# A change to a kernel

A Trainium2 kernel in raw Bass. Each change is traced through the code before it is run; then its result is given, and at the end why.

## The inputs

From the reference program:

~~~python
D_MODEL = 1024
BATCH = 1
SEQ = 256
DEPTH = 2
HEAD_DIM = 64
ROT_DIM = HEAD_DIM // 4
ROPE_THETA = 500000.0
NORM_EPS = 1e-6
NEG_INF = -1e30
MOBA_HEADS = 8
MOBA_BLOCK = 256
MOBA_TOPK = 3
MOBA_Q_CHUNK = 32
NSA_HEADS = 8
NSA_KV_HEADS = 2
NSA_GROUP = NSA_HEADS // NSA_KV_HEADS
NSA_CMP_LEN = 32
NSA_CMP_STRIDE = 16
NSA_CMP_HIDDEN = 256
NSA_SEL_BLOCK = 64
NSA_SEL_TOPK = 16
NSA_WINDOW = 512
NSA_Q_CHUNK = 32
NSA_FORCE = 1e4
DIFF_HEADS = 8
DIFF_QK_DIM = HEAD_DIM
DIFF_V_DIM = 2 * HEAD_DIM
DIFF_Q_CHUNK = 128
FFN_HIDDEN = -(-8 * D_MODEL // (3 * 256)) * 256
MOBA_W = MOBA_HEADS * HEAD_DIM
NSA_Q_W = NSA_HEADS * HEAD_DIM
NSA_KV_W = 3 * 2 * NSA_KV_HEADS * HEAD_DIM
NSA_GATE_W = 3 * NSA_HEADS
SPARSE_IN = 3 * MOBA_W + NSA_Q_W + NSA_KV_W + NSA_GATE_W
SPARSE_SPLITS = [MOBA_W, 2 * MOBA_W, 3 * MOBA_W, 3 * MOBA_W + NSA_Q_W, 3 * MOBA_W + NSA_Q_W + NSA_KV_W]
SPARSE_OUT = MOBA_W + NSA_Q_W
DIFF_OUT = DIFF_HEADS * DIFF_V_DIM
GRID_W = 64
CTX_LEN = 256
def setup_inputs(seed=0):
    out = dict(first_inputs(seed))
    for name, value in second_inputs(seed + 1).items():
        if name != "x":
            out[name + "_2"] = value
    return out
def setup_inputs(seed=0):
    import zlib
    import numpy as np
    out = dict(_drawn_inputs(seed))
    spreads = {}
    factors = {'attn_norm': 4.057,
     'moba_q_norm': 8.0,
     'moba_k_norm': 8.0,
     'nsa_q_norm': 8.0,
     'nsa_k_norm': 8.0,
     'nsa_cmp_pos': 7.296,
     'diff_q_norm': 8.0,
     'diff_k_norm': 8.0,
     'diff_out_norm': 5.885,
     'ctx_2': 4.216,
     'norm_g_2': 4.592,
     'pool_scale_2': 8.0,
     'attn_q_g_2': 28.529,
     'attn_k_g_2': 27.093,
     'final_g_2': 8.243}
    for name, (base, spread) in spreads.items():
        noise = np.random.default_rng([zlib.crc32(name.encode()), seed]).standard_normal(out[name].shape)
        drawn = base * np.exp(spread * noise) if base else spread * noise
        out[name] = __import__('jax').numpy.asarray(drawn.astype(out[name].dtype))
    for name, factor in factors.items():
        out[name] = (out[name] * factor).astype(out[name].dtype)
    return out
~~~

## The kernel

This version passes the check below. Parts that the changes do not touch are left out, as marked.

~~~python
from contextlib import ExitStack
import numpy as np
import concourse.bass as bass
from concourse import mybir
F32 = mybir.dt.float32
F32R = mybir.dt.float32r
BF16 = mybir.dt.bfloat16
I32 = mybir.dt.int32
ALU = mybir.AluOpType
ACT = mybir.ActivationFunctionType
AX = mybir.AxisListType.X
P = 128
D = 1024
S = 256
TT = S // P
KT = D // P
# ... lines 17 to 25 left out
LAM_INIT = 0.8 - 0.6 * float(np.exp(-0.3 * 1))
POOL_WINDOWS = (2, 4, 8, 16)
CONST_COLS = {}
_at = 0
for _name, _n in (("ident", 128), ("causal", 256), ("cmp_neg", 32), ("cmp_ok", 32), ("ax_cos", 128), ("ax_sin", 128),
                  ("inv_freq", 8), ("sel0", 128), ("sel1", 128), ("spread", 128), ("headmask", 512)):
# ... lines 32 to 37 stand in the diff
        a, b = CONST_COLS[name]
        c[:, a:b] = value.reshape(P, b - a)
    i = np.arange(P)
    put("ident", np.eye(P, dtype=np.float32))
    causal = np.where(i[None, :] <= i[:, None], 0.0, NEG).astype(np.float32)
    put("causal", np.stack([causal[64 * a + i % 64] for a in range(2)], 1))
    neg = np.full((P, 2, 16), NEG, np.float32)
    ok = np.zeros((P, 2, 16), np.float32)
    for t in range(TT):
        valid = (np.arange(NCMP) * 16 + 31)[None, :] <= (t * P + i)[:, None]
        neg[:, t, :NCMP] = np.where(valid, 0.0, NEG)
# ... lines 49 to 52 left out
    inv = (np.float32(10000.0) ** (-np.arange(0, half, 2, dtype=np.float32) / np.float32(half))).astype(np.float32)
    tok = (np.arange(TT)[None, :] * P + i[:, None])
    ang = np.stack([(tok // 64).astype(np.float32)[..., None] * inv, (tok % 64).astype(np.float32)[..., None] * inv], 2)
    put("ax_cos", np.cos(ang.astype(np.float64)).astype(np.float32))
    put("ax_sin", np.sin(ang.astype(np.float64)).astype(np.float32))
    rot = HD // 4
    invf = (np.float32(1.0) / (np.float32(500000.0) ** (np.arange(0, rot, 2, dtype=np.float32) / np.float32(rot)))).astype(np.float32)
    put("inv_freq", np.tile(invf, (P, 1)))
    put("sel0", np.tile((i % 32 == 0).astype(np.float32)[:, None], (1, P)))
    put("sel1", np.tile((i % 32 == 1).astype(np.float32)[:, None], (1, P)))
    spread = np.zeros((P, P), np.float32)
# ... lines 64 to 66 left out
    hm = np.zeros((P, 8, 64), np.float32)
    for h in range(8):
        hm[h * 16:h * 16 + NCMP, h] = 1.0
    put("headmask", hm)
    pool = np.zeros((4, S, S), np.float32)
    for g, w in enumerate(POOL_WINDOWS):
        for t in range(S):
# ... lines 74 to 80 stand in the diff
          nsa_cmp_w1, nsa_cmp_w2, diff_w_in, diff_w_out, diff_q_norm, diff_k_norm, diff_lambda,
          diff_out_norm, c_2, ctx_2, c_ctx_2, ada_w_2, ada_b_2, norm_g_2, mlp_w1_2, mlp_w2_2,
          pool_w_2, pool_scale_2, attn_w_qkv_2, attn_w_o_2, attn_q_g_2, attn_k_g_2, final_g_2,
          consts, pool_mats, out):
    stack = ExitStack()
    with stack:
        def sb(name, shape, dt=F32):
            return stack.enter_context(nc.sbuf_tensor(name, shape, dt))
        sems = {}
        def sem(name):
            if name not in sems:
                sems[name] = stack.enter_context(nc.semaphore(name))
            return sems[name]
        res = sb("res", [P, 2, TT, D])
        hT = sb("hT", [P, 2, KT, S], F32R)
        hT_hi, hT_lo = hT[:, 0], hT[:, 1]
        act_hi = sb("act_hi", [P, 2, 2 * S], F32R)
        act_lo = sb("act_lo", [P, 2, 2 * S], F32R)
        work = sb("work", [P, 16384])
        wraw = sb("wraw", [P, 4, 2048])
        whi = sb("whi", [P, 2, 2048], F32R)
        wlo = sb("wlo", [P, 2, 2048], F32R)
        ring = sb("ring", [P, 2, 2048])
        modrow = sb("modrow", [P, 6, 256])
        gate_b = sb("gate_b", [P, D])
# ... lines 106 to 110 left out
        cpad = sb("cpad", [P, 2, KT, 32])
        modT = sb("modT", [P, 4, 2, 2, 2, KT])
        modA = sb("modA", [P, 4, 2, 2, KT])
# ... lines 114 to 141 left out
        ps = stack.enter_context(nc.psum_tensor("ps", [P, 8, 512], F32))
# ... lines 143 to 145 left out
        def wk(a, n):
            return work[:, a:a + n]
        ident = const("ident")
        D_BANKS = (4, 5, 6, 2)
# ... lines 150 to 152 left out
        TO_ROWS, TO_HIDDEN = (6, 0, 1, 3), (6, 3, 2, 4)
# ... lines 154 to 162 left out
        xn = wk(12288, 2048).rearrange("p (t n) -> p t n", t=TT)
# ... lines 164 to 218 left out
        def unit_source(s_, i):
            kind = s_["kind"]
            if kind in ("row", "down"):
                at = 2 * i
# ... lines 223 to 225 left out
            if kind == "pair":
                at = (i // 2) * 256
                return s_["srcs"][i % 2][:, :, at:at + 256]
            at = i * 256
# ... lines 230 to 242 left out
        tile0_done, quarter_done = sem("tile0_done"), sem("quarter_done")
        raw_full = [sem(f"raw_full{j}") for j in range(4)]
        hi_ready, lo_ready, unit_done = sem("hi_ready"), sem("lo_ready"), sem("unit_done")
# ... lines 246 to 299 left out
        def ring_dma(eng, r):
# ... lines 301 to 312 left out
            at = v * D
# ... lines 314 to 318 left out
        PANEL_KIND = ["rows"] * 3 + ["res", "res"] + ["rows"] * 3 + ["res", "res"] + ["res"] * 4 + ["rows"] * 3 + ["res", "res"]
        act_emptied, dve_emptied = sem("act_emptied"), sem("dve_emptied")
        act_count, dve_count = [0], [0]
# ... lines 322 to 328 left out
        NORMS = [(0, 0, 0), (0, 0, 1), (0, 1, 0), (0, 1, 1), (0, 2, 0), (0, 2, 1), (1, 2, 0), (1, 2, 1),
                 (1, 3, 0), (0, 3, 0), (0, 3, 1)]
        RESIDUALS_BEFORE = [0, 1, 2, 3, 4, 5, 6, 7, 8, 8, 9, 10]
        GATES = [(0, 0, 0), (0, 0, 1), (1, 0, 0), (1, 0, 1), (2, 0, 0), (2, 0, 1), (2, 1, 0), (2, 1, 1), (3, 0, 0), (3, 0, 1)]
        res_panels = [n for n, k_ in enumerate(PANEL_KIND) if k_ == "res"]
        ROW_PANELS = [n for n, k_ in enumerate(PANEL_KIND) if k_ == "rows"]
        HT_STEPS = (0, 1, 2, 4, 6)
        T_BANKS = [TO_HIDDEN if n in (1, 3, 5, 7, 10) else TO_ROWS for n in range(len(NORMS))]
# ... lines 337 to 381 left out
        def heads_of(layer, n):
            if layer == 0:
# ... lines 384 to 390 left out
                at = 14384 if n == 1 else 7728
# ... lines 392 to 403 left out
        def _(sp):
# ... lines 405 to 415 left out
            sp.dma_start(res[:, 0, :, :], x[0].rearrange("(t p) n -> p t n", p=P)).then_inc(xl, 16)
# ... lines 417 to 449 left out
            for s_ in segs:
# ... lines 451 to 453 left out
                for i in range(s_["count"]):
# ... lines 455 to 462 left out
                    if s_["name"] == "up0" and i == 7:
                        sp.dma_start(res[:, 1, :, :], ctx_2[0].rearrange("(t p) n -> p t n", p=P)).then_inc(sem("ctx_landed"), 16)
            sp.dma_start(final_g, final_g_2.rearrange("(a n) -> a n", a=1).to_broadcast([P, D])).then_inc(sem("final_landed"), 16)
            for t in range(TT):
                for h in range(2):
                    cols = slice(512 * h, 512 * h + 512)
                    sp.wait_ge(sem("out_ready"), 2 * t + h + 1)
                    sp.dma_start(out[0, t * P:(t + 1) * P, cols], xn[:, t, cols]).then_inc(sem("stored"), 16)
            sp.wait_ge(sem("stored"), 32 * TT)
        @block.scalar
        def _(act):
# ... lines 474 to 479 left out
            gate_no = [0]
# ... lines 481 to 493 left out
            def bias(l):
                for strm in range(2 if l >= 2 else 1):
                    act.dma_start(modrow[strm:P:32, :, :], adab[l].rearrange("a (v j n) -> (a j) v n", v=6, j=4)).then_inc(bias_landed, 16)
            def bias_last(slots):
                for strm in range(2):
                    for v, w in slots:
                        act.dma_start(modrow[strm:P:32, v:w, :], adab[3][:, v * D:w * D].rearrange("a (v j n) -> (a j) v n", v=w - v, j=4)).then_inc(bias_landed, 16)
            def split_weights(s_, i):
# ... lines 502 to 505 left out
                if s_["kind"] == "down":
                    act.wait_ge(hid_done, hid_base[s_["name"][4:]] + i + 1)
                    at = 512 * i
                    nc.scalar.activation(act_hi[:, u % 2, :], hid[:, at:at + 512], ACT.Copy)
                w = unit_width(s_)
                for h in range(2):
                    part = slice(h * w // 2, (h + 1) * w // 2)
                    nc.scalar.activation(whi[:, u % 2, part], raw_view(u)[:, part], ACT.Copy).then_inc(hi_ready, 1)
# ... lines 514 to 517 left out
            def hidden_out(s_, i):
# ... lines 519 to 526 left out
                else:
# ... lines 528 to 531 left out
                    at = 512 * i
                    nc.scalar.activation(hid[:, at:at + 512], hbuf[:, b, :], ACT.Square).then_inc(hid_done, 1)
# ... lines 534 to 550 left out
            def square_heads(layer, n):
                views, _, sq, _, panel = heads_of(layer, n)
                act.wait_ge(act_emptied, act_count[panel + 1])
                act.wait_ge(dve_emptied, dve_count[panel + 1])
# ... lines 555 to 570 left out
            def panel_rows(rows, col, width):
                act.wait_ge(tile0_done, ROW_PANELS.index(panel_no[0]) + 1)
                for h in range(2):
                    w = min(512, width - 512 * h)
                    nc.scalar.activation(rows[:, 0, col + 512 * h:col + 512 * h + w], ps[:, D_BANKS[h], 0:w], ACT.Copy).then_inc(act_emptied, 1)
            def next_panel():
                panel_no[0] += 1
            def norm_rows():
                n = norm_no[0]
                norm_no[0] += 1
                strm = NORMS[n][0] if n < len(NORMS) else 0
# ... lines 582 to 586 left out
                for t in range(TT):
                    for h in range(2):
                        if n > 0:
                            act.wait_ge(sem("res_ready"), 4 * RESIDUALS_BEFORE[n] - 3 + 2 * t + h)
# ... lines 591 to 597 left out
                if n < len(NORMS):
                    act.wait_ge(sem("root_inverse"), n + 1)
                    for h in range(2):
                        cols = slice(512 * h, 512 * h + 512)
                        nc.scalar.activation(xn[:, 1, cols], res[:, strm, 1, cols], ACT.Copy, scale=rstat[:, 1:2]).then_inc(sem("xn_act"), 1)
            def root_table():
                nc.scalar.activation(mark[0:1, 2:3], mark[0:1, 3:4], ACT.Sqrt)
            def norm_columns(blocks=(1, 3)):
                n = norm_no[0] - 1
                strm, l, f = NORMS[n]
                for b in blocks:
# ... lines 609 to 618 left out
                    nc.scalar.activation(hT_hi[:, 2 * b:2 * b + 2, :], full[:, 2 * b:2 * b + 2, :], ACT.Copy).then_inc(sem("hT_hi_act"), 1)
# ... lines 620 to 624 left out
            def gate():
                e = gate_no[0]
                gate_no[0] += 1
                if e > 0:
                    act.wait_ge(dve_emptied, dve_count[res_panels[e - 1] + 1])
                for h in range(2):
                    act.wait_ge(gate_psum, 2 * e + h + 1)
                    nc.scalar.activation(gate_b[:, 512 * h:512 * h + 512], ps[:, D_BANKS[h], :], ACT.Copy).then_inc(gate_copied, 1)
# ... lines 633 to 679 left out
            def out_turn(stage):
                for b in range(4):
                    act.wait_ge(sem(f"out_turned{stage}"), b + 1)
                    nc.scalar.activation(hT_hi[:, 2 * b:2 * b + 2, :], ps[:, H_BANKS[b], :].rearrange("p (k n) -> p k n", k=2), ACT.Copy).then_inc(sem(f"out_hi{stage}"), 1)
# ... lines 684 to 740 left out
            def split_half(u, h):
                act.wait_ge(*raw_landed(u))
                act.wait_ge(unit_done, u - 1)
                part = slice(h * 1024, (h + 1) * 1024)
                nc.scalar.activation(whi[:, u % 2, part], raw_view(u)[:, part], ACT.Copy).then_inc(hi_ready, 1)
            def compression(i):
# ... lines 747 to 749 left out
                if i in (3, 4, 6, 7):
                    n = (3, 4, 6, 7).index(i)
# ... lines 752 to 784 left out
            norm(spread_gate=True)
            bias(2)
            held_split("out1")
            stream("up1")
            stream("down1", hold_last=True)
# ... lines 790 to 796 stand in the diff
                    held_split("down1")
                    ring_fill(74)
                    bias_last(((0, 2), (3, 5)))
                else:
                    held_split("down20")
                    ring_fill(80)
                gate_no[0] += 1
# ... lines 804 to 839 left out
        def _(dve):
# ... lines 841 to 845 left out
            gate_no = [0]
# ... lines 847 to 850 left out
            def vector_out(g):
# ... lines 852 to 857 left out
                at = v * 256
                m = modrow[:, :, :].rearrange("p v n -> p (v n)")[:, at:at + 256]
                nc.vector.tensor_tensor(m, ps[:, ADA_BANK, 0:256], m, ALU.add).then_inc(mod_rows, 1)
# ... lines 861 to 866 left out
            def first_columns(h):
# ... lines 868 to 871 left out
                nc.vector.tensor_tensor(rows, ps[lo:hi, ADA_BANK, :], rows, ALU.add).then_inc(mod_rows, 1)
# ... lines 873 to 877 left out
                done, at = (first_half, mod_ready)[h], 4 * h
                nc.vector.scalar_tensor_tensor(out=modA[:, 0, 0, 0, at:at + 4], in0=modT[:, 0, 0, 0, 1, at:at + 4], scalar=1.0,
                                               in1=paramT[:, at:at + 4], op0=ALU.add, op1=ALU.mult).then_inc(done, 1)
                dve.wait_ge(done, 1)
            def columns(l, f):
# ... lines 883 to 890 left out
                for strm in range(2 if l >= 2 else 1):
                    ins = nc.vector.scalar_tensor_tensor(out=modA[:, l, strm, f, :], in0=modT[:, l, strm, f, 1, :], scalar=1.0,
                                                         in1=paramT[:, g:g + 8], op0=ALU.add, op1=ALU.mult)
                ins.then_inc(mod_ready, 1)
                dve.wait_ge(mod_ready, 2 * l + f + 1)
            def split_weights(s_, i):
                u = s_["base"] + i
                dve.wait_ge(hi_ready, 2 * u + 1)
                if s_["kind"] == "down":
                    at = 512 * i
                    nc.vector.tensor_tensor(act_lo[:, u % 2, :], hid[:, at:at + 512], act_hi[:, u % 2, :].bitcast(F32), ALU.subtract)
                w = unit_width(s_)
                for h in range(2):
                    part = slice(h * w // 2, (h + 1) * w // 2)
                    if h == 1:
                        dve.wait_ge(hi_ready, 2 * u + 2)
                    nc.vector.tensor_tensor(wlo[:, u % 2, part], raw_view(u)[:, part], whi[:, u % 2, part].bitcast(F32), ALU.subtract).then_inc(lo_ready, 1)
# ... lines 908 to 911 left out
            def hidden_out(s_, i):
# ... lines 913 to 925 left out
                nc.vector.tensor_reduce(dst.rearrange("p (f n) -> p f n", f=2), hidden_banks(i), AX, ALU.add).then_inc(hid_sum, 1)
# ... lines 927 to 955 left out
            def panel_rows(rows, col, width):
                dve.wait_ge(unit_done, panel_end[panel_no[0]])
                panel_no[0] += 1
                for h in range(2):
                    w = min(512, width - 512 * h)
                    nc.vector.tensor_copy(rows[:, 1, col + 512 * h:col + 512 * h + w], ps[:, D_BANKS[2 + h], 0:w]).then_inc(dve_emptied, 1)
# ... lines 962 to 968 stand in the diff
                if GATES[e][0] == 2 and GATES[e][2] == 0:
                    dve.wait_ge(sem("pool_gate"), 2 * (GATES[e][1] + 1))
                else:
                    dve.wait_ge(gate_copied, 2 * sum(1 for g in GATES[:e + 1] if not (g[0] == 2 and g[2] == 0)))
                tmp = xn
                if norm_no[0] > 0:
                    dve.wait_ge(sem("hT_ready"), len(HT_STEPS) * norm_no[0])
# ... lines 976 to 985 stand in the diff
                dve.wait_ge(sem("res_ready"), 4 * gate_no[0])
            def rsqrt(n):
                x, y, z = stat[:, 0:n], rstat[:, 0:n], nwt[:, 0:n]
                link(nc.vector.tensor_scalar(nwt_i[:, 0:n], stat[:, 0:n].bitcast(I32), 1, None, ALU.logical_shift_right))
                link(nc.vector.tensor_scalar(rstat[:, 0:n].bitcast(I32), nwt_i[:, 0:n], -1.0, float(0x5F3759DF), ALU.mult, ALU.add))
                nc.vector.tensor_scalar(x, x, -0.5, None, ALU.mult)
                for _ in range(3):
                    link(nc.vector.tensor_tensor(z, y, y, ALU.mult))
                    link(nc.vector.tensor_tensor(z, z, x, ALU.mult))
                    link(nc.vector.scalar_tensor_tensor(out=y, in0=z, scalar=1.5, in1=y, op0=ALU.add, op1=ALU.mult))
            def norm_rows():
                n = norm_no[0]
                norm_no[0] += 1
                strm = NORMS[n][0] if n < len(NORMS) else 0
                for t in range(TT):
                    dve.wait_ge(sem("squares"), 4 * n + 2 * t + 2)
                    a, b = sums[:, n % 2, t, 0:1], sums[:, n % 2, t, 1:2]
                    ins = nc.vector.scalar_tensor_tensor(out=stat[:, t:t + 1], in0=a, scalar=EPS, in1=b, op0=ALU.add, op1=ALU.add)
# ... lines 1004 to 1010 left out
                nc.vector.scalar_tensor_tensor(out=y, in0=z, scalar=1.5, in1=y, op0=ALU.add, op1=ALU.mult).then_inc(sem("root_inverse"), 1)
                dve.wait_ge(sem("root_inverse"), n + 1)
                if n < len(NORMS):
                    for h in range(2):
                        cols = slice(512 * h, 512 * h + 512)
                        nc.vector.tensor_scalar(xn[:, 0, cols], res[:, strm, 0, cols], rstat[:, 0:1], None, ALU.mult).then_inc(sem("xn_ready"), 1)
            def norm_columns(blocks=(0, 1)):
                n = norm_no[0] - 1
                strm, l, f = NORMS[n]
                if n in PLAIN:
                    s_ = (n - 4) // 2
                    dve.wait_ge(sem("pool_landed"), 32 * (s_ + 1))
                    for h in range(2):
                        dve.wait_ge(gate_psum, 2 * (4 + 2 * s_) + h + 1)
                        nc.vector.tensor_tensor(gate_b[:, 512 * h:512 * h + 512], ps[:, D_BANKS[h], :], wk(2048 + 512 * h, 512), ALU.mult).then_inc(sem("pool_gate"), 1)
                def modulated(k):
                    src = ps[:, T_BANKS[n][k // 2], (k % 2) * S:(k % 2 + 1) * S]
                    if n in PLAIN:
                        return nc.vector.tensor_scalar(full[:, k, :], src, modA[:, l, strm, f, k:k + 1], None, ALU.mult)
                    return nc.vector.tensor_scalar(full[:, k, :], src, modA[:, l, strm, f, k:k + 1], modT[:, l, strm, f, 0, k:k + 1], ALU.mult, ALU.add)
                def low(ks):
                    nc.vector.tensor_tensor(hT_lo[:, ks, :], full[:, ks, :], hT_hi[:, ks, :].bitcast(F32), ALU.subtract).then_inc(sem("hT_ready"), 1)
                if 0 in blocks:
                    dve.wait_ge(sem("xT_psum"), 4 * n + 1)
                    for k in (0, 1):
                        link(modulated(k))
                        link(nc.vector.tensor_copy(hT_hi[:, k:k + 1, :], full[:, k:k + 1, :]))
                        low(slice(k, k + 1))
                    dve.wait_ge(sem("hT_hi_act"), 2 * n + 1)
                    low(slice(2, 4))
                if 1 in blocks:
# ... lines 1042 to 1044 left out
                    link(nc.vector.tensor_copy(hT_hi[:, 4:6, :], full[:, 4:6, :]))
                    low(slice(4, 6))
                    dve.wait_ge(sem("hT_hi_act"), 2 * n + 2)
                    low(slice(6, 8))
# ... lines 1049 to 1051 left out
            def head_norm(layer, h, parts):
# ... lines 1053 to 1063 left out
                for part in parts:
                    if part == 0:
                        dve.wait_ge(head_squares, TT * (HEADS.index((layer, h)) + 1))
# ... lines 1067 to 1097 left out
            def attention(stage, beside=None, between=None):
# ... lines 1099 to 1126 left out
                def take(i):
                    dve.wait_ge(a.pv, i + 1)
                    if stage == 0:
# ... lines 1130 to 1150 left out
                        tmp = hbuf[:, 0, 0:256].rearrange("p (m t d) -> p m t d", m=2, t=TT)
# ... lines 1152 to 1184 left out
            def out_turn(stage):
                for b in range(4):
                    dve.wait_ge(sem(f"out_hi{stage}"), b + 1)
                    nc.vector.tensor_tensor(hT_lo[:, 2 * b:2 * b + 2, :], ps[:, H_BANKS[b], :].rearrange("p (k n) -> p k n", k=2),
                                            hT_hi[:, 2 * b:2 * b + 2, :].bitcast(F32), ALU.subtract).then_inc(sem(f"out_lo{stage}"), 1)
# ... lines 1190 to 1287 left out
            def split_half(u, h):
                dve.wait_ge(hi_ready, 2 * u + 1 + h)
                part = slice(h * 1024, (h + 1) * 1024)
                nc.vector.tensor_tensor(wlo[:, u % 2, part], raw_view(u)[:, part], whi[:, u % 2, part].bitcast(F32), ALU.subtract).then_inc(lo_ready, 1)
# ... lines 1292 to 1363 left out
            nc.vector.tensor_reduce(lam_s[:, 0:2], lt, AX, ALU.add).then_inc(sem("lam_sum"), 1)
# ... lines 1365 to 1455 left out
        def _(pe):
            mm = nc.tensor.matmul
# ... lines 1458 to 1460 left out
            gate_no = [0]
            bank7 = [None]
            gate_out = [None]
            BY_K = [(t, h, kk) for kk in range(2) for t in range(TT) for h in range(2)]
            BY_TILE = [(t, h, kk) for t in range(TT) for kk in range(2) for h in range(2)]
            LAST_BANK_LATER = [(t, h, kk) for kk in range(2) for t, h in ((0, 0), (0, 1), (1, 0))] + [(1, 1, 0), (1, 1, 1)]
            BY_QUARTER = [(t, h, kk) for t in range(TT) for h in range(2) for kk in range(2)]
            fed = [None]
            def fed_wait(k):
                if fed[0] is not None and k in fed[0][2]:
                    pe.wait_ge(fed[0][0], fed[0][1] + fed[0][2].index(k) + 1)
# ... lines 1472 to 1492 left out
            def first_vectors(h):
                if h == 1:
                    pe.wait_ge(first_half, 1)
                for v in range(2):
                    for half in range(2):
                        r = 4 * h + 2 * v + half
                        ring_wait(pe, r)
                        for kk in range(4):
                            kt = 4 * half + kk
                            for cc in range(2):
                                c_ = 2 * h + cc
                                ins = mm(ps[32 * c_:32 * c_ + 32, ADA_BANK, 256 * v:256 * v + 256], cpad[:, 0, kt, :],
                                         ring_view(r)[:, kk * 512 + 256 * cc:kk * 512 + 256 * (cc + 1)], start=(kt == 0), stop=(kt == KT - 1))
                        ins.then_inc(ring_used, 1)
            def first_columns(h):
                pe.wait_ge(mod_rows, h + 1)
                lo, hi = 64 * h, 64 * h + 64
                for w in range(2):
                    for q in range(2):
                        at = (2 * w + q) * 64
                        ins = nc.tensor.transpose(ps[:, ADA_BANK, at:at + 64], modrow[lo:hi, w, q * P:(q + 1) * P], ident[lo:hi, lo:hi])
# ... lines 1514 to 1526 left out
            def three(dst, s_hi, s_lo, m_hi, m_lo, start, stop, skip=False):
                mm(dst, s_hi, m_hi, start=start, stop=False, skip_group_check=skip)
                mm(dst, s_hi, m_lo, start=False, stop=False, skip_group_check=skip)
                return mm(dst, s_lo, m_hi, start=False, stop=stop, skip_group_check=skip)
            def emptied(n, t):
# ... lines 1532 to 1535 left out
                if t == 0:
                    if act_count[n]:
                        pe.wait_ge(act_emptied, act_count[n])
                    if PANEL_KIND[n - 1] == "res":
                        pe.wait_ge(dve_emptied, dve_count[n])
                elif dve_count[n]:
                    pe.wait_ge(dve_emptied, dve_count[n])
            def vector_units(g, first, last):
                for j in range(first, last):
                    vector_unit(g, j)
            def row_segment(name, ada=False, beside=None):
# ... lines 1547 to 1550 left out
                for i in range(4):
# ... lines 1552 to 1556 left out
                    res_kind = PANEL_KIND[n] == "res"
                    for t, h, kk in BY_TILE if i == 0 or i == 3 and not res_kind else BY_QUARTER if i == 3 else BY_K:
                        k = 2 * i + kk
                        if t == 0 and h == 0:
                            fed_wait(k)
                            unit_wait(u, kk)
                        if k == 0 and h == 0:
# ... lines 1564 to 1575 stand in the diff
                u = s_["base"] + i
                unit_wait(u, 0)
                if i >= 3:
                    pe.wait_ge(hid_sum, sum_base[s_["name"][2:]] + i - 2)
                if i == 1:
                    pe.wait_ge(*gate_out[0])
                for f, k in [(f, k) for k in range(KT) for f in range(2)] if i == 0 else [(f, k) for f in range(2) for k in range(KT)]:
                    if f == 0 and i == 0:
                        fed_wait(k)
                    if f == 0 and k == KT // 2:
                        unit_wait(u, 1)
                    c0 = k * 256 + f * P
                    bank = HIDDEN_BANKS[i % 3] + f
                    mm(ps[:, bank, :], whi[:, u % 2, c0:c0 + P], hT[:, :, k, :], start=(k == 0), stop=False, skip_group_check=True)
                    ins = mm(ps[:, bank, 0:S], wlo[:, u % 2, c0:c0 + P], hT_hi[:, k, :], start=False, stop=(k == KT - 1), skip_group_check=True)
# ... lines 1591 to 1599 left out
            def down_segment(name, beside=None):
# ... lines 1601 to 1604 left out
                    emptied(n0, t)
                tag = s_["name"][4:]
                summed = sum_base[tag] + by_name["up" + tag]["count"]
                pe.wait_ge(hid_sum, summed - 2)
# ... lines 1609 to 1615 stand in the diff
                            pe.wait_ge(hid_sum, summed - 1)
                        c0 = kk * 1024 + 512 * h
# ... lines 1618 to 1625 stand in the diff
                    unit(i)
                    if 0 <= i - off < 4 * many:
                        vector_unit(first + (i - off) // 4, (i - off) % 4)
                    if beside is not None:
                        beside(i)
            def norm():
                n = norm_no[0]
                norm_no[0] += 1
# ... lines 1634 to 1640 stand in the diff
                        pe.wait_ge(sem("xn_ready"), 2 * n + 1 + b // 2)
                        pe.wait_ge(sem("xn_act"), 2 * n + 1 + b // 2)
                    if b == 3 and T_BANKS[n] is TO_HIDDEN:
                        pe.wait_ge(*gate_out[0])
# ... lines 1645 to 1652 stand in the diff
                fed[0] = (sem("hT_ready"), len(HT_STEPS) * n, HT_STEPS)
            def idle_products(bank, many):
                for _ in range(many):
                    mm(ps[:, bank, :], half_r[:, 0:P], causal_r[:, :, :, :].rearrange("p h b n -> p (h b n)"), start=True, stop=True, skip_group_check=True)
            def gate():
                l, strm, f = GATES[gate_no[0]]
                e = gate_no[0]
                gate_no[0] += 1
# ... lines 1661 to 1666 left out
                for h in range(2):
                    for c_ in range(2):
                        j = 2 * h + c_
                        sl = const("sel1" if strm else "sel0")
                        if c_:
                            pe.wait_ge(sem("gate_half"), gate_no[0] * 2 - 1 + h)
                        ins = mm(ps[:, D_BANKS[h], 256 * c_:256 * (c_ + 1)], sl[32 * j:32 * j + 32, :], modrow[32 * j:32 * j + 32, 2 + 3 * f, :],
                                 start=True, stop=True)
                        ins.then_inc(gate_psum if c_ else sem("gate_half"), 1)
                if pooled:
                    gate_out[0] = (sem("pool_gate"), 2 * strm + 2)
                else:
                    gate_out[0] = (gate_copied, 2 * sum(1 for g in GATES[:e + 1] if not (g[0] == 2 and g[2] == 0)))
            def turns(stage, first=0, last=None):
                groups = q_groups(stage)
                last = len(groups) if last is None else last
                for g in range(first, last):
# ... lines 1684 to 1687 left out
                    elif stage == 0 and g == 3:
                        pe.wait_ge(dve_emptied, dve_count[3])
# ... lines 1690 to 1696 left out
            def attention(stage, beside=None):
# ... lines 1698 to 1710 left out
                def scores(i):
                    if i >= 2:
                        pe.wait_ge(a.exps, i - 1)
                    if stage == 3:
                        for m in range(2):
                            bank = 2 * (i % 2) + m
                            ins = mm(ps[:, bank, :], qt3[:, i, m * P:(m + 1) * P], kt3[:, i // 2, :], start=True, stop=True)
                    else:
                        for half in range(2):
                            for m in range(2):
                                lo, hi = HD * m, HD * m + HD
                                bank = 2 * (i % 2) + m
                                mm(ps[:, bank, 0:256], half_r[lo:hi, HD - HD * half:3 * HD - HD * half], causal_r[lo:hi, half, :, :].rearrange("p b n -> p (b n)"),
                                   start=(half == 0), stop=False, skip_group_check=True)
# ... lines 1725 to 1825 left out
            def compression(i):
# ... lines 1827 to 1840 left out
                if i == 2:
                    pe.wait_ge(sem("cmp_kv_sb"), 1)
                    for g in range(2):
                        four = vcr[0:NCMP, g * HD:(g + 1) * HD].rearrange("p (r d) -> p r d", r=1).to_broadcast([NCMP, 4, HD])
                        ins = mm(ps[:, LINK_BANK, 4 * g * HD:4 * (g + 1) * HD].rearrange("p (r d) -> p r d", r=4), const("spread")[0:NCMP, :], four, start=True, stop=True)
                    ins.then_inc(sem("cmp_vrep"), 1)
                if i == 3:
                    pe.wait_ge(sem("cmp_vbd"), 1)
                    for t in range(TT):
                        for pair in range(4):
                            at = 128 * t + 32 * pair
                            ins = mm(ps[:, LINK_BANK, at:at + 32], qt0[:, 8 + pair, t * P:(t + 1) * P], kcs[:, pair // 2, :, :].rearrange("p m n -> p (m n)"),
# ... lines 1853 to 1859 left out
                if i in (9, 11):
# ... lines 1861 to 1865 left out
                    mm(ps[:, LINK_BANK, :], cmp_T[:, t, :], vbd, start=True, stop=True).then_inc(sem("cmp_pv"), 1)
# ... lines 1867 to 1897 left out
            for strm in range(2):
                if strm == 0:
# ... lines 1900 to 1905 left out
                s_ = by_name[f"pool{strm}"]
# ... lines 1907 to 1910 left out
                for t in range(TT):
                    emptied(n, t)
                    for g in range(4):
                        for kk in range(2):
                            k = 2 * g + kk
                            if t == 0:
# ... lines 1917 to 1923 stand in the diff
                    vector_units(18, 0, 2)
                else:
                    vector_units(19, 2, 4)
                gate()
                norm()
                up_segment(f"up2{strm}")
                if strm == 1:
                    columns(3, 0, 20)
                down_segment(f"down2{strm}")
# ... lines 1933 to 1958 left out
def kernel(**inputs):
# ... lines 1960 to 1965 left out
    consts, pool_mats = shape_constants()
    for name, a in [(n, _np.ascontiguousarray(inputs[n])) for n in _INS] + [("consts", consts), ("pool_mats", pool_mats)]:
        arrays[f"in_{name}_dram"] = a
        args.append(nc.dram_tensor(f"in_{name}_dram", a.shape, _mybir.dt.from_np(a.dtype), kind="ExternalInput").ap())
    args.append(nc.dram_tensor("out_0_dram", (1, S, D), F32, kind="ExternalOutput").ap())
# ... lines 1971 to 1973 left out
~~~

## The check

Each version is built for the chip and then run in the instruction-level simulator with its race detector on. The run must end, and the outputs must be finite and agree with the reference within bounds. A version can fail by a data race, a semaphore race, a deadlock, NaN or inf, wrong values, a read of memory that it has not written, or a refusal by the build. The simulator fills memory that was never written with NaN and refuses most reads of bytes that still belong to an earlier tile.

## Change 1, to the kernel above

~~~diff
--- before.py
+++ after.py
@@ -32,6 +32,8 @@
     CONST_COLS[_name] = (_at, _at + _n)
     _at += _n
 NCONST = _at
+POOL_BAND = P + max(POOL_WINDOWS) // 2
+POOL_COL = (0, S - POOL_BAND)
 def shape_constants():
     c = np.zeros((P, NCONST), np.float32)
     def put(name, value):
@@ -74,7 +76,9 @@
             lo, hi = max(t - w // 2, 0), min(t + w - w // 2, S)
             pool[g, lo:hi, t] += np.float32(1.0) / np.float32(hi - lo)
             pool[g, t, t] -= 1.0
-    pool = pool.reshape(4, TT, P, S).transpose(2, 0, 1, 3).reshape(P, 4 * TT * S)
+    pool = pool.reshape(4, TT, P, S)
+    pool = np.stack([pool[:, t, :, POOL_COL[t]:POOL_COL[t] + POOL_BAND] for t in range(TT)], axis=1)
+    pool = pool.transpose(2, 0, 1, 3).reshape(P, 4 * TT * POOL_BAND)
     return c, np.ascontiguousarray(pool)
 def build(nc, x, c, positions, ada_w, ada_b, attn_norm, ffn_norm, ffn_w_gate, ffn_w_up, ffn_w_down,
           sp_w_in, sp_w_out, moba_q_norm, moba_k_norm, nsa_q_norm, nsa_k_norm, nsa_cmp_pos,
@@ -790,7 +794,7 @@
             next_panel()
             for s_ in range(2):
                 act.wait_ge(unit_done, panel_end[9 if s_ == 0 else 11])
-                act.dma_start(wk(0, 2048), pool_mats).then_inc(sem("pool_landed"), 16)
+                act.dma_start(wk(0, 4 * TT * POOL_BAND), pool_mats).then_inc(sem("pool_landed"), 16)
                 act.dma_start(wk(2048, D), pool_scale_2[0:1].to_broadcast([P, D])).then_inc(sem("pool_landed"), 16)
                 norm()
                 if s_ == 0:
@@ -962,7 +966,7 @@
             def residual(strm):
                 n = panel_no[0]
                 panel_no[0] += 1
-                quarters = 3 * res_panels.index(n)
+                quarters = 4 * res_panels.index(n)
                 dve.wait_ge(quarter_done, quarters + 1)
                 e = gate_no[0]
                 gate_no[0] += 1
@@ -976,10 +980,19 @@
                 for t in range(TT):
                     for h in range(2):
                         q, cols = 2 * t + h, slice(512 * h, 512 * h + 512)
+                        if q:
+                            dve.wait_ge(quarter_done, quarters + q + 1)
                         if q == 3:
+                            left, right = slice(512, 768), slice(768, 1024)
+                            nc.vector.tensor_tensor(tmp[:, t, left], ps[:, D_BANKS[q], 0:256], gate_b[:, left], ALU.mult).then_inc(sem("res_left"), 1)
+                            dve.wait_ge(sem("res_left"), 2 * gate_no[0] - 1)
+                            nc.vector.tensor_tensor(res[:, strm, t, left], res[:, strm, t, left], tmp[:, t, left], ALU.add).then_inc(sem("res_left"), 1)
                             dve.wait_ge(unit_done, panel_end[n])
-                        elif q:
-                            dve.wait_ge(quarter_done, quarters + q + 1)
+                            nc.vector.tensor_tensor(tmp[:, t, right], ps[:, D_BANKS[q], 256:512], gate_b[:, right], ALU.mult).then_inc(dve_emptied, 1)
+                            dve.wait_ge(dve_emptied, dve_count[n] + q + 1)
+                            dve.wait_ge(sem("res_left"), 2 * gate_no[0])
+                            nc.vector.tensor_tensor(res[:, strm, t, right], res[:, strm, t, right], tmp[:, t, right], ALU.add).then_inc(sem("res_ready"), 1)
+                            continue
                         nc.vector.tensor_tensor(tmp[:, t, cols], ps[:, D_BANKS[q], :], gate_b[:, cols], ALU.mult).then_inc(dve_emptied, 1)
                         dve.wait_ge(dve_emptied, dve_count[n] + q + 1)
                         nc.vector.tensor_tensor(res[:, strm, t, cols], res[:, strm, t, cols], tmp[:, t, cols], ALU.add).then_inc(sem("res_ready"), 1)
@@ -1564,12 +1577,22 @@
                             emptied(n, t)
                         wd = min(512, w - 512 * h)
                         c0 = kk * w + 512 * h
+                        if res_kind and i == 3 and (t, h) == (1, 1):
+                            continue
                         ins = three(ps[:, D_BANKS[2 * t + h], 0:wd], hT_hi[:, k, t * P:(t + 1) * P], hT_lo[:, k, t * P:(t + 1) * P],
                                     whi[:, u % 2, c0:c0 + wd], wlo[:, u % 2, c0:c0 + wd], k == 0, k == KT - 1)
                         if k == KT - 1 and res_kind and (t, h) != (1, 1):
                             ins.then_inc(quarter_done, 1)
                         if k == KT - 1 and not res_kind and (t, h) == (0, 1):
                             ins.then_inc(tile0_done, 1)
+                    if res_kind and i == 3:
+                        for c_ in range(2):
+                            for kk in range(2):
+                                k, c0 = 2 * i + kk, kk * w + 512 + 256 * c_
+                                ins = three(ps[:, D_BANKS[3], 256 * c_:256 * c_ + 256], hT_hi[:, k, P:2 * P], hT_lo[:, k, P:2 * P],
+                                            whi[:, u % 2, c0:c0 + 256], wlo[:, u % 2, c0:c0 + 256], False, k == KT - 1, True)
+                            if c_ == 0:
+                                ins.then_inc(quarter_done, 1)
                     ins.then_inc(unit_done, 1)
                 fed[0] = None
             def hidden_unit(s_, i):
@@ -1609,7 +1632,7 @@
                 def unit(i):
                     u = s_["base"] + i
                     last = i == s_["count"] - 1
-                    for t, h, kk in BY_QUARTER if last else LAST_BANK_LATER if i == 0 else BY_K:
+                    for t, h, kk in BY_QUARTER[:6] if last else LAST_BANK_LATER if i == 0 else BY_K:
                         if t == 0 and h == 0:
                             unit_wait(u, kk)
                         if i == 0 and (t, h, kk) == (1, 1, 0):
@@ -1618,8 +1641,16 @@
                         a0 = kk * S + t * P
                         ins = three(ps[:, D_BANKS[2 * t + h], :], act_hi[:, u % 2, a0:a0 + P], act_lo[:, u % 2, a0:a0 + P],
                                     whi[:, u % 2, c0:c0 + 512], wlo[:, u % 2, c0:c0 + 512], i == 0 and kk == 0, last and kk == 1, True)
-                        if last and kk == 1 and (t, h) != (1, 1):
+                        if last and kk == 1:
                             ins.then_inc(quarter_done, 1)
+                    if last:
+                        for c_ in range(2):
+                            for kk in range(2):
+                                c0, a0 = kk * 1024 + 512 + 256 * c_, kk * S + P
+                                ins = three(ps[:, D_BANKS[3], 256 * c_:256 * c_ + 256], act_hi[:, u % 2, a0:a0 + P], act_lo[:, u % 2, a0:a0 + P],
+                                            whi[:, u % 2, c0:c0 + 256], wlo[:, u % 2, c0:c0 + 256], False, kk == 1, True)
+                            if c_ == 0:
+                                ins.then_inc(quarter_done, 1)
                     ins.then_inc(unit_done, 1)
                 first, many, off = STREAM_PLAN.get(name, (0, 0, 0))
                 for i in range(s_["count"]):
@@ -1634,7 +1665,7 @@
                 strm = NORMS[n][0]
                 if n in PLAIN:
                     pe.wait_ge(sem("pool_landed"), 32 * (1 if n == 4 else 2))
-                mats = wk(0, 2048).rearrange("p (g j n) -> p g j n", g=4, j=TT)
+                mats = wk(0, 4 * TT * POOL_BAND).rearrange("p (g j n) -> p g j n", g=4, j=TT)
                 idle_products(IDLE_BANK, IDLE_NORM.get(n, 0))
                 for b in range(4):
                     if b % 2 == 0:
@@ -1645,8 +1676,9 @@
                     for k in (2 * b, 2 * b + 1):
                         for t in range(TT):
                             if n in PLAIN:
-                                ins = mm(ps[:, T_BANKS[n][b], (k % 2) * S:(k % 2 + 1) * S], xn[:, t, k * P:(k + 1) * P], mats[:, b, t, :],
-                                         start=(t == 0), stop=(t == TT - 1))
+                                at = (k % 2) * S + POOL_COL[t]
+                                ins = mm(ps[:, T_BANKS[n][b], at:at + POOL_BAND], xn[:, t, k * P:(k + 1) * P], mats[:, b, t, :],
+                                         start=(t == 0), stop=(t == TT - 1), skip_group_check=True)
                             else:
                                 ins = nc.tensor.transpose(ps[:, T_BANKS[n][b], (k % 2) * S + t * P:(k % 2) * S + (t + 1) * P], xn[:, t, k * P:(k + 1) * P], ident)
                     ins.then_inc(sem("xT_psum"), 1)
@@ -1917,7 +1949,7 @@
                                 fed_wait(k)
                             ins = three(ps[:, D_BANKS[2 * t + g // 2], (g % 2) * 256:(g % 2 + 1) * 256], hT_hi[:, k, t * P:(t + 1) * P], hT_lo[:, k, t * P:(t + 1) * P],
                                         whi[:, u % 2, k * 256:(k + 1) * 256], wlo[:, u % 2, k * 256:(k + 1) * 256], kk == 0, kk == 1)
-                        if (t, g) in ((0, 1), (0, 3), (1, 1)):
+                        if (t, g) in ((0, 1), (0, 3), (1, 1), (1, 2)):
                             ins.then_inc(quarter_done, 1)
                 ins.then_inc(unit_done, 1)
                 if strm == 0:
~~~

### Trace

1. The hunks, in order.
   - Constants: `POOL_BAND` = 128 + 16 // 2 = 136, and `POOL_COL` = (0, 120).
   - `shape_constants`: pool becomes [128, 4·2·136 = 1088].
   - Scalar DMA: fills wk(0, 1088) instead of wk(0, 2048).
   - `residual`: `quarter_done` base is now 4 per panel. The fourth quarter is cut into columns 0:256 and 256:512 of bank `D_BANKS[3]`. New semaphore `res_left`.
   - `row_segment`: on i == 3 of a res panel the (1, 1) products leave the loop and run as two 256-column halves. `quarter_done` is raised after the left half.
   - `down_segment`: the same for the last unit, with `BY_QUARTER[:6]`.
   - `norm` on the tensor queue: `mats` view of 136 columns, output at `(k % 2) * S + POOL_COL[t]`, `skip_group_check=True`.
   - Pool products: a fourth `quarter_done` at (t, g) = (1, 2).

2. Does the band keep every nonzero? Column t takes rows from max(t − w/2, 0) up to, not including, min(t + w − w/2, 256). With w = 16, row s needs t ≤ s + 8 and t ≥ s − 7. Row tile 0 (s up to 127) reaches t = 135, inside columns 0 to 135. Row tile 1 (s from 128) starts at t = 121, inside 120 to 255. The `-1.0` diagonal is inside too. Nothing is lost.

3. Is the layout consistent? Each stacked slice is [4, 128, 136]; the stack gives [4, 2, 128, 136], and `transpose(2, 0, 1, 3)` gives p, g, j, n. The view `"p (g j n) -> p g j n", g=4, j=TT` gets n = 136. The DRAM tensor takes `a.shape`, so the DMA sides both hold 1088 columns. `pool_scale` stays at wk(2048, D), and its reader still uses `wk(2048 + 512 * h, 512)`. `pool_landed` still gets 32 per stream.

4. Are the PSUM columns outside the overlap right? For k even, t = 0 writes columns 0 to 135 with `start=True`; t = 1 writes 120 to 255 with `start=False`. The Trainium skill's PSUM page states that a first matmul clears the written-bits of the whole 2 KiB bank on the quadrants written, and a later one adds where a bit is set and overwrites where it is clear. So 120 to 135 add and 136 to 255 overwrite. For k odd, t = 0 writes 256 to 391 and clears the bank's bits again, but the even half is already complete and its data stays. Then 376 to 391 add and 392 to 511 overwrite. All 512 columns are correct and written.

5. Do the `quarter_done` counts match? Row segment, i = 3: (0,0), (0,1) and (1,0) at k = 7 give three, and the c_ = 0 half gives one. Down segment: three from `BY_QUARTER[:6]` with kk = 1, plus one. Pool: (0,1), (0,3), (1,1), (1,2) make four. The reader waits base + 1, + 2, + 3, + 4 with base 4·index. For the first res panel that is 1 to 4, for the second 5 to 8, for the tenth 37 to 40. No wait starves.

6. Do the skipped products lose a wait? `fed_wait`, `unit_wait` and `emptied` stand before the `continue` and fire only on h == 0, so (1, 1) carried none. The halves use k = 6 and 7 and c0 = kk·1024 + 512 + 256·c_, so both halves together cover the second 512 columns of each k. `start=False` adds onto products k = 0 to 5 in bank 2. In the down segment the start for (1, 1) is at i = 0, kk = 0, through `LAST_BANK_LATER`. Sums are unchanged. How the builder treats a group opened with its check on and closed with it off is not printed.

7. Does `res_left` count right? `gate_no[0]` is already incremented: the first residual waits 1 after the multiply and 2 after the add; the last of ten waits 19 and 20. Only the vector queue raises it. `dve_emptied` still rises four times per res panel and `res_ready` four times, so the scalar waits `4 * RESIDUALS_BEFORE[n] - 3 + 2 * t + h` still reach their values. The fourth `dve_emptied` comes from the right multiply, issued after the wait that proves the left multiply complete.

8. What orders the left read against the right products? `D_BANKS = (4, 5, 6, 2)`, so the last quarter is bank 2 on all 128 partitions. The tensor queue raises `quarter_done` on the last c_ = 0 product and goes directly into six products for c_ = 1, writing `ps[:, D_BANKS[3], 256:512]`, with no wait between. The vector queue passes `dve.wait_ge(quarter_done, quarters + q + 1)` and issues `nc.vector.tensor_tensor(tmp[:, t, left], ps[:, D_BANKS[q], 0:256], ...)`. Its `unit_done` wait stands only after the left add.

9. The bytes are disjoint: columns 0:256 are read while 256:512 are written, so no stale value follows by address. The bank is the same in every quadrant, though. The Trainium skill's PSUM page states that a TensorE write and a VectorE read of one bank and quadrant at once raise a collision error, disjoint columns included, and that the hardware does not arbitrate. Could VectorE always be late enough? It has q2's multiply and add ahead of it, but no semaphore makes PE finish c_ = 1 first. Before the change `q == 3` waited on `unit_done`, so the bank was quiet; that protection is gone for the left half.

10. Do the other two sites repeat it? In `down_segment` the c_ = 0 increment is followed at once by c_ = 1 products into the same bank. In the pool products (1, 2) raises the count, then g = 3 writes `ps[:, D_BANKS[3], 256:512]`. All ten residuals therefore have the unordered pair, the earliest being panel 3, the first attention output.

11. Weighing: the pool band, counts and sums hold, so values, deadlock and unwritten reads are unlikely. The unordered pair on bank 2 is present at the first residual and would be met first, as a PSUM bank conflict reported as a race. The remaining doubt is whether the checker treats disjoint columns of one bank as a conflict, or whether timing keeps the accesses apart. The forecast is a data race.

Verdict before the run: it fails with a data race (chance of passing: 22 in 100).

### Result

The version failed with a data race.

~~~text
PsumBankConflict: PSUM bank conflict (core 0): DVE READ(ps) and the earlier PE WRITE(ps) both use PSUM bank 2, partitions 0-31, and nothing orders them: the earlier instruction is PE instruction #1009 and engine DVE is only synchronized with PE instructions through #1003.
Prior Instruction I-7063 :  PE Matmult out=[dt.float32@ps_set+1280:[[4096, 128], [1, 256]]] in=[dt.float32r@whi_set+3840:[[4096, 128], [1, 256]], dt.float32r@hT_set+3968:[[4096, 128], [1, 128]]] start_tensor_calc=False stop_tensor_calc=True tile_size=(128, 128) tile_position=(0, 0)  update:S[unit_done]++1
Current Instruction I-3361 : DVE TensorTensor wait:S[quarter_done]>=4 out=[dt.float32@work_set+13824:[[16384, 128], [1, 256]]] in=[dt.float32@ps_set+1024:[[4096, 128], [1, 256]], dt.float32@gate_b_set+512:[[1024, 128], [1, 256]]] op=AluOpType.mult  update:S[res_left]++1
~~~

## Trying a fix

Steps 8 to 10 found it: PE #1009 (I-7063), at ps+1280, is the right half in bank 2; DVE I-3361, at ps+1024, is the left multiply after quarter_done>=4, synchronized only through #1003. It needs unit_done first; the shared residual covers all three producers.

~~~diff
--- before.py
+++ after.py
@@ -985,8 +985,8 @@
                         if q == 3:
                             left, right = slice(512, 768), slice(768, 1024)
+                            dve.wait_ge(unit_done, panel_end[n])
                             nc.vector.tensor_tensor(tmp[:, t, left], ps[:, D_BANKS[q], 0:256], gate_b[:, left], ALU.mult).then_inc(sem("res_left"), 1)
                             dve.wait_ge(sem("res_left"), 2 * gate_no[0] - 1)
                             nc.vector.tensor_tensor(res[:, strm, t, left], res[:, strm, t, left], tmp[:, t, left], ALU.add).then_inc(sem("res_left"), 1)
-                            dve.wait_ge(unit_done, panel_end[n])
                             nc.vector.tensor_tensor(tmp[:, t, right], ps[:, D_BANKS[q], 256:512], gate_b[:, right], ALU.mult).then_inc(dve_emptied, 1)
                             dve.wait_ge(dve_emptied, dve_count[n] + q + 1)
~~~

With unit_done awaited before the left multiply, every product into bank 2 has finished before DVE reads either half. All counts stay as they were, and PE needs nothing from the left half to reach unit_done, so no cycle arises. The split and the pool band remain. The price is the left half's overlap with the right products. The main risk is a later fault in the banded pool products, which the first run never reached; their overlap arithmetic holds, so a pass is likely. Chance of passing: 88 in 100.

The patched version stopped with an error in the simulator.

~~~text
RuntimeError: Attempt to read from psum tensor ps but that data is in the middle of an accumulation group. 
~~~

### A second try, on top of the first

The bank conflict is gone; a fault it hid now shows. The message, which names no instruction, says ps was read inside an open accumulation group. Two printed places close a group differently from how it opened. In row_segment, bank 2's group opens checked and 512 wide at k = 0, yet the halves close it with skip=True. In norm, t = 0 starts on columns 0:136 and t = 1's stop names only 120:256, both with `skip_group_check=True`. Which one fired is not printed; the first is likely, as panel 3 comes earlier. Hidden units never stop columns 256:512 either, but open and close at one address, unchecked throughout. Repair must close each group over the columns it opened, check on: full-width last products in row_segment, and three separate column groups in the band. The down segment is unchecked throughout and closes all its columns.

~~~diff
--- before.py
+++ after.py
@@ -1578,20 +1578,10 @@
                         wd = min(512, w - 512 * h)
                         c0 = kk * w + 512 * h
-                        if res_kind and i == 3 and (t, h) == (1, 1):
-                            continue
                         ins = three(ps[:, D_BANKS[2 * t + h], 0:wd], hT_hi[:, k, t * P:(t + 1) * P], hT_lo[:, k, t * P:(t + 1) * P],
                                     whi[:, u % 2, c0:c0 + wd], wlo[:, u % 2, c0:c0 + wd], k == 0, k == KT - 1)
-                        if k == KT - 1 and res_kind and (t, h) != (1, 1):
+                        if i == 3 and res_kind and kk == (0 if (t, h) == (1, 1) else 1):
                             ins.then_inc(quarter_done, 1)
                         if k == KT - 1 and not res_kind and (t, h) == (0, 1):
                             ins.then_inc(tile0_done, 1)
-                    if res_kind and i == 3:
-                        for c_ in range(2):
-                            for kk in range(2):
-                                k, c0 = 2 * i + kk, kk * w + 512 + 256 * c_
-                                ins = three(ps[:, D_BANKS[3], 256 * c_:256 * c_ + 256], hT_hi[:, k, P:2 * P], hT_lo[:, k, P:2 * P],
-                                            whi[:, u % 2, c0:c0 + 256], wlo[:, u % 2, c0:c0 + 256], False, k == KT - 1, True)
-                            if c_ == 0:
-                                ins.then_inc(quarter_done, 1)
                     ins.then_inc(unit_done, 1)
                 fed[0] = None
@@ -1677,7 +1667,8 @@
                         for t in range(TT):
                             if n in PLAIN:
-                                at = (k % 2) * S + POOL_COL[t]
-                                ins = mm(ps[:, T_BANKS[n][b], at:at + POOL_BAND], xn[:, t, k * P:(k + 1) * P], mats[:, b, t, :],
-                                         start=(t == 0), stop=(t == TT - 1), skip_group_check=True)
+                                at = (k % 2) * S
+                                for lo, hi in ((0, POOL_COL[1]), (POOL_COL[1], POOL_BAND)) if t == 0 else ((POOL_COL[1], POOL_BAND), (POOL_BAND, S)):
+                                    ins = mm(ps[:, T_BANKS[n][b], at + lo:at + hi], xn[:, t, k * P:(k + 1) * P], mats[:, b, t, lo - POOL_COL[t]:hi - POOL_COL[t]],
+                                             start=(t == 0 or lo == POOL_BAND), stop=(t == 1 or hi == POOL_COL[1]))
                             else:
                                 ins = nc.tensor.transpose(ps[:, T_BANKS[n][b], (k % 2) * S + t * P:(k % 2) * S + (t + 1) * P], xn[:, t, k * P:(k + 1) * P], ident)
~~~

Every group in both places now opens and closes over the same columns with its check on, and each pool group ends before the next start clears bits. The row segment still raises quarter_done four times; the fourth comes at (1, 1) with kk = 0, and unit_done guards the read. Band pieces of 120, 16 and 120 columns cover 256. The remaining risk is the down segment, whose unchecked halves still close a group opened at full width. Chance of passing: 84 in 100.

The patched version passed the check.

The pass confirms both cures together; the version was not run on a chip. The `unit_done` wait supplies the needed order and gives up the left half's overlap; the row segment's halves go too, while the band stays. The `norm` hunk was not tested alone, so it is not proven needed. "Two printed places" omits `down_segment`, and "must close" over the opened columns is too strong: its halves still pass, unchecked throughout.

## Why change 1 failed

The rule that decides the first fault is in the Trainium skill's PSUM page: two engines may not be in one bank and quadrant at once, disjoint columns included. Before the change the fourth quarter's multiply stood behind the `unit_done` wait, after the panel's last product.

A chip would be harmed wherever the two overlap in time, because the page measures a collision error and wrong data for the reader.

The second fault is one of bookkeeping in the simulator: an accumulation group opened with its check on has to be seen to close before its columns are read. The row segment opened bank 2's group with the group check on and closed it with `skip_group_check=True`, so the closing products likely did not count as its end. The groups of `down_segment` skip the check from first product to last, and they pass with the same halves. The message gives no place, and both the row segment and `norm` were patched in one try, so the row segment is the likely site and not a proven one.

The trace in hindsight. The forecast was right. Step 8 decided it, finding no wait between the `c_ == 0` increment and the `c_ == 1` products, and step 9 supplied the rule that disjoint columns do not help.

Recounting holds for the band (135 and 121 as its edges), the 1088 columns, and ten res panels giving counts up to 40. The first result settles step 11's doubt: the checker does object to disjoint columns of one bank. Step 6 left open how a group opened with its check on and closed with it off is treated. The build accepts it, and the second run, which stopped in the simulator on an open group, likely answers it. The patched version keeps the 1088-column pool layout and passes, which supports steps 2 and 3; it splits each banded product into separate column groups, so it does not test step 4's order of writes as it stood.

To carry over. When a change lets VectorE start on part of a PSUM bank earlier, check whether TensorE still has products to write anywhere in that bank and quadrant after the increment that releases the reader; disjoint columns do not separate them. When it also splits or narrows the last products of an accumulation group, check that the simulator still sees the group close before its columns are read; a group opened with its check on and closed with it off is the likely miss here.
